# Rework of the decoder kernel's output tail (transposes, evacuation and stores split by column half), together with a longer lag for the low-part operands and a later place for the norm-factor broadcasts

A Trainium2 kernel in raw Bass, reviewed for correctness before it was run.

## The reference

~~~python
import jax
import jax.numpy as jnp
from jax import lax
import numpy as np
D_MODEL = 1024
BATCH = 1
SEQ = 1024
DEPTH = 2
N_MIXERS = 3
ROPE_THETA = 500000.0
EPS = 1e-6
BLOCK = 128
A_HEADS = 16
A_KV_HEADS = 4
A_HEAD_DIM = D_MODEL // A_HEADS
A_ROT_DIM = A_HEAD_DIM // 4
A_WINDOW = 128
B_CONV_WIDTH = 3
C_HEADS = 16
C_NOPE_DIM = 64
C_ROPE_DIM = 32
C_V_DIM = 64
C_Q_RANK = 384
C_KV_RANK = 256
D_FF = ((8 * D_MODEL + 767) // 768) * 256
N_LAYERS_A = (DEPTH + N_MIXERS - 1) // N_MIXERS
N_LAYERS_B = (DEPTH + N_MIXERS - 2) // N_MIXERS
N_LAYERS_C = DEPTH // N_MIXERS
kernel_name = 'hybrid_swa_sink_shortconv_mla_swiglu'
def rms_norm(x, g):
    xf = x.astype(jnp.float32)
    y = xf * lax.rsqrt(jnp.mean(xf * xf, axis=-1, keepdims=True) + EPS)
    return (y * g.astype(jnp.float32)).astype(x.dtype)
def rotate(x, pos):
    r = x.shape[-1]
    inv_freq = ROPE_THETA ** (-jnp.arange(0, r, 2, dtype=jnp.float32) / r)
    ang = pos.astype(jnp.float32)[:, :, None] * inv_freq
    cos = jnp.cos(ang)[:, :, None, :]
    sin = jnp.sin(ang)[:, :, None, :]
    x1, x2 = jnp.split(x.astype(jnp.float32), 2, axis=-1)
    out = jnp.concatenate([x1 * cos - x2 * sin, x2 * cos + x1 * sin], axis=-1)
    return out.astype(x.dtype)
def swa_sink_attention(h, pos, w_qkv, q_norm, k_norm, sinks, w_o):
    b, s, _ = h.shape
    hq, hkv, hd = A_HEADS, A_KV_HEADS, A_HEAD_DIM
    grp = hq // hkv
    nblk = s // BLOCK
    q, k, v = jnp.split(h @ w_qkv, [hq * hd, (hq + hkv) * hd], axis=-1)
    q = rms_norm(q.reshape(b, s, hq, hd), q_norm)
    k = rms_norm(k.reshape(b, s, hkv, hd), k_norm)
    v = v.reshape(b, s, hkv, hd)
    q = jnp.concatenate([rotate(q[..., :A_ROT_DIM], pos), q[..., A_ROT_DIM:]], axis=-1)
    k = jnp.concatenate([rotate(k[..., :A_ROT_DIM], pos), k[..., A_ROT_DIM:]], axis=-1)
    qb = q.reshape(b, nblk, BLOCK, hkv, grp, hd)
    kb = k.reshape(b, nblk, BLOCK, hkv, hd)
    vb = v.reshape(b, nblk, BLOCK, hkv, hd)
    pad = ((0, 0), (1, 0), (0, 0), (0, 0), (0, 0))
    kw = jnp.concatenate([jnp.pad(kb, pad)[:, :-1], kb], axis=2)
    vw = jnp.concatenate([jnp.pad(vb, pad)[:, :-1], vb], axis=2)
    scores = jnp.einsum('bnqkgd,bnjkd->bnkgqj', qb, kw).astype(jnp.float32) * (hd ** -0.5)
    qi = jnp.arange(BLOCK)[:, None]
    kj = jnp.arange(2 * BLOCK)[None, :]
    delta = qi + BLOCK - kj
    band = (delta >= 0) & (delta < A_WINDOW)
    has_prev = (jnp.arange(nblk) > 0)[:, None, None] | (kj >= BLOCK)[None]
    valid = band[None] & has_prev
    scores = jnp.where(valid[None, :, None, None], scores, -jnp.inf)
    sink = sinks.astype(jnp.float32).reshape(hkv, grp)[None, None, :, :, None, None]
    m = jnp.maximum(jnp.max(scores, axis=-1, keepdims=True), sink)
    p = jnp.exp(scores - m)
    p = p / (jnp.sum(p, axis=-1, keepdims=True) + jnp.exp(sink - m))
    o = jnp.einsum('bnkgqj,bnjkd->bnqkgd', p.astype(vw.dtype), vw)
    return o.reshape(b, s, hq * hd) @ w_o
def short_conv_mixer(h, w_in, conv_w, w_out):
    s = h.shape[1]
    b_gate, c_gate, u = jnp.split(h @ w_in, 3, axis=-1)
    z = c_gate * u
    zp = jnp.pad(z, ((0, 0), (B_CONV_WIDTH - 1, 0), (0, 0)))
    y = sum(conv_w[i] * zp[:, i:i + s] for i in range(B_CONV_WIDTH))
    return (b_gate * y) @ w_out
def mla_attention(h, pos, w_down, q_a_norm, kv_a_norm, w_q_up, w_kv_up, q_norm, k_norm, w_o):
    b, s, _ = h.shape
    nh = C_HEADS
    dqk = C_NOPE_DIM + C_ROPE_DIM
    nblk = s // BLOCK
    cq, ckv, k_rope = jnp.split(h @ w_down, [C_Q_RANK, C_Q_RANK + C_KV_RANK], axis=-1)
    cq = rms_norm(cq, q_a_norm)
    ckv = rms_norm(ckv, kv_a_norm)
    q = (cq @ w_q_up).reshape(b, s, nh, dqk)
    k_nope, v = jnp.split((ckv @ w_kv_up).reshape(b, s, nh, C_NOPE_DIM + C_V_DIM), [C_NOPE_DIM], axis=-1)
    k = jnp.concatenate([k_nope, jnp.broadcast_to(k_rope[:, :, None, :], (b, s, nh, C_ROPE_DIM))], axis=-1)
    q = rms_norm(q, q_norm)
    k = rms_norm(k, k_norm)
    q = jnp.concatenate([q[..., :C_NOPE_DIM], rotate(q[..., C_NOPE_DIM:], pos)], axis=-1)
    k = jnp.concatenate([k[..., :C_NOPE_DIM], rotate(k[..., C_NOPE_DIM:], pos)], axis=-1)
    scale = dqk ** -0.5
    kpos = jnp.arange(s)
    qblocks = jnp.moveaxis(q.reshape(b, nblk, BLOCK, nh, dqk), 1, 0)
    def block_attn(args):
        qblk, j = args
        sc = jnp.einsum('bqhd,bkhd->bhqk', qblk, k).astype(jnp.float32) * scale
        qpos = j * BLOCK + jnp.arange(BLOCK)
        sc = jnp.where(kpos[None, :] <= qpos[:, None], sc, -jnp.inf)
        p = jax.nn.softmax(sc, axis=-1)
        return jnp.einsum('bhqk,bkhd->bqhd', p.astype(v.dtype), v)
    o = lax.map(block_attn, (qblocks, jnp.arange(nblk)))
    o = jnp.moveaxis(o, 0, 1).reshape(b, s, nh * C_V_DIM)
    return o @ w_o
def swiglu_ffn(h, w_gate_up, w_down):
    gate, up = jnp.split(h @ w_gate_up, 2, axis=-1)
    return (jax.nn.silu(gate) * up) @ w_down
def _normal(key, shape, scale):
    return jax.random.normal(key, shape, jnp.float32) * scale
def setup_inputs(seed: int = 0) -> dict:
    key = jax.random.key(seed)
    ks = jax.random.split(key, 24)
    d = D_MODEL
    out_scale = (2 * DEPTH) ** -0.5
    qkv_width = (A_HEADS + 2 * A_KV_HEADS) * A_HEAD_DIM
    dqk = C_NOPE_DIM + C_ROPE_DIM
    return {
        'x': _normal(ks[0], (BATCH, SEQ, d), 1.0),
        'positions': jax.random.randint(ks[1], (BATCH, 1), 0, 4096, dtype=jnp.int32) + jnp.arange(SEQ, dtype=jnp.int32)[None, :],
        'mix_norm': 1.0 + _normal(ks[2], (DEPTH, d), 0.02),
        'ffn_norm': 1.0 + _normal(ks[3], (DEPTH, d), 0.02),
        'a_w_qkv': _normal(ks[4], (N_LAYERS_A, d, qkv_width), d ** -0.5),
        'a_q_norm': 1.0 + _normal(ks[5], (N_LAYERS_A, A_HEAD_DIM), 0.02),
        'a_k_norm': 1.0 + _normal(ks[6], (N_LAYERS_A, A_HEAD_DIM), 0.02),
        'a_sinks': _normal(ks[7], (N_LAYERS_A, A_HEADS), 0.5),
        'a_w_o': _normal(ks[8], (N_LAYERS_A, A_HEADS * A_HEAD_DIM, d), (A_HEADS * A_HEAD_DIM) ** -0.5 * out_scale),
        'b_w_in': _normal(ks[9], (N_LAYERS_B, d, 3 * d), d ** -0.5),
        'b_conv_w': _normal(ks[10], (N_LAYERS_B, B_CONV_WIDTH, d), B_CONV_WIDTH ** -0.5),
        'b_w_out': _normal(ks[11], (N_LAYERS_B, d, d), d ** -0.5 * out_scale),
        'c_w_down': _normal(ks[12], (N_LAYERS_C, d, C_Q_RANK + C_KV_RANK + C_ROPE_DIM), d ** -0.5),
        'c_q_a_norm': 1.0 + _normal(ks[13], (N_LAYERS_C, C_Q_RANK), 0.02),
        'c_kv_a_norm': 1.0 + _normal(ks[14], (N_LAYERS_C, C_KV_RANK), 0.02),
        'c_w_q_up': _normal(ks[15], (N_LAYERS_C, C_Q_RANK, C_HEADS * dqk), C_Q_RANK ** -0.5),
        'c_w_kv_up': _normal(ks[16], (N_LAYERS_C, C_KV_RANK, C_HEADS * (C_NOPE_DIM + C_V_DIM)), C_KV_RANK ** -0.5),
        'c_q_norm': 1.0 + _normal(ks[17], (N_LAYERS_C, dqk), 0.02),
        'c_k_norm': 1.0 + _normal(ks[18], (N_LAYERS_C, dqk), 0.02),
        'c_w_o': _normal(ks[19], (N_LAYERS_C, C_HEADS * C_V_DIM, d), (C_HEADS * C_V_DIM) ** -0.5 * out_scale),
        'f_w_gate_up': _normal(ks[20], (DEPTH, d, 2 * D_FF), d ** -0.5),
        'f_w_down': _normal(ks[21], (DEPTH, D_FF, d), D_FF ** -0.5 * out_scale),
    }
def reference(x, positions, mix_norm, ffn_norm, a_w_qkv, a_q_norm, a_k_norm, a_sinks, a_w_o, b_w_in, b_conv_w, b_w_out, c_w_down, c_q_a_norm, c_kv_a_norm, c_w_q_up, c_w_kv_up, c_q_norm, c_k_norm, c_w_o, f_w_gate_up, f_w_down):
    for i in range(DEPTH):
        kind = i % N_MIXERS
        j = i // N_MIXERS
        h = rms_norm(x, mix_norm[i])
        if kind == 0:
            y = swa_sink_attention(h, positions, a_w_qkv[j], a_q_norm[j], a_k_norm[j], a_sinks[j], a_w_o[j])
        elif kind == 1:
            y = short_conv_mixer(h, b_w_in[j], b_conv_w[j], b_w_out[j])
        else:
            y = mla_attention(h, positions, c_w_down[j], c_q_a_norm[j], c_kv_a_norm[j], c_w_q_up[j], c_w_kv_up[j], c_q_norm[j], c_k_norm[j], c_w_o[j])
        x = x + y
        h = rms_norm(x, ffn_norm[i])
        x = x + swiglu_ffn(h, f_w_gate_up[i], f_w_down[i])
    return x
_drawn_inputs = setup_inputs
def setup_inputs(seed=0):
    import zlib
    import numpy as np
    out = dict(_drawn_inputs(seed))
    spreads = {}
    factors = {'mix_norm': 3.528, 'ffn_norm': 4.784, 'a_q_norm': 8.0, 'a_k_norm': 8.0, 'a_sinks': 29.915}
    for name, (base, spread) in spreads.items():
        noise = np.random.default_rng([zlib.crc32(name.encode()), seed]).standard_normal(out[name].shape)
        drawn = base * np.exp(spread * noise) if base else spread * noise
        out[name] = jnp.asarray(drawn.astype(out[name].dtype))
    for name, factor in factors.items():
        out[name] = (out[name] * factor).astype(out[name].dtype)
    return out
~~~

## The kernel before

This version passed the check below.

Parts that the change does not touch are left out, as marked.

~~~python
import concourse.bass as bass
import numpy as np
from concourse import mybir
F32 = mybir.dt.float32
F32R = mybir.dt.float32r
I32 = mybir.dt.int32
ALU = mybir.AluOpType
ACT = mybir.ActivationFunctionType
AX_X = mybir.AxisListType.X
P = 128
D = 1024
S = 1024
KT = D // P
NBLK = S // P
HALF = 512
HB = HALF // P
EPS = 1e-6
FF = ((8 * D + 767) // 768) * 256
HQ, HKV, HD = 16, 4, 64
GRP = HQ // HKV
NQK = HQ + HKV
QKW = NQK * HD
QKVW = (HQ + 2 * HKV) * HD
ROT = HD // 4
THETA = 500000.0
CW = 3
PIECE = 1024
NEG = -1e30
AHEAD = 3
Q_PIECES = QKVW * D // P // PIECE
O_PIECES = D // P
F_CHUNKS = FF // P // 2
F_PER = 6
C_CHUNKS = D // P // 2
C_PER = 8
class Phase:
    def __init__(self, base, n, per, ring, stages, landed):
        self.base, self.n, self.per, self.ring, self.stages = base, n, per, ring, stages
        self.landed = list(landed)
        self.after = [v + (n // stages if s < stages else 0) for s, v in enumerate(landed)]
    def piece(self, c, j):
        return c * self.per + (self.base + j)
    def slot(self, j):
        return j % self.ring
    def stage(self, j):
        return j % self.stages
    def arrival(self, c, j):
        return c * (16 * (self.per // self.stages)) + 16 * (self.landed[j % self.stages] + j // self.stages + 1)
PH_Q = Phase(0, Q_PIECES, 4, 4, 4, [0, 0, 0, 0])
PH_O = Phase(PH_Q.base + PH_Q.n, O_PIECES, 4, 4, 4, PH_Q.after)
PH_F0 = Phase(PH_O.base + PH_O.n, F_CHUNKS * F_PER, F_PER, 6, 3, PH_O.after)
PH_C = Phase(PH_F0.base + PH_F0.n, C_CHUNKS * C_PER, C_PER, 4, 4, PH_F0.after)
PH_F1 = Phase(PH_C.base + PH_C.n, F_CHUNKS * F_PER, F_PER, 6, 3, PH_C.after)
PH_F = [PH_F0, PH_F1]
N_PIECES = PH_F1.base + PH_F1.n
D_O, D_F0 = 0, 16 * 4
D_C = D_F0 + 16 * F_CHUNKS
D_F1 = D_C + 16 * C_CHUNKS
D_F = [D_F0, D_F1]
T_F = [0, 2 * F_CHUNKS]
A_F = [0, 2 * F_CHUNKS + 2 * C_CHUNKS]
A_C = 2 * F_CHUNKS
U_C = 2 * 2 * F_CHUNKS
U_F = [0, 2 * F_CHUNKS + 2 * C_CHUNKS]
INV_FREQ = np.float32(THETA) ** (-np.arange(0, ROT, 2, dtype=np.float32) / np.float32(ROT))
ROUND = 1.5 * 2.0 ** 23
PI_IN = 3.1415925
C_ANGLES = 12
# ... lines 69 to 75 left out
TWO_PI = parts_of(2 * np.pi, 8, 4)
def pt_count(n, last):
    done = min(n, HKV) + 2 * max(n - HKV, 0)
    return done + (1 if n < HKV or not last else 2)
HEAD_GROUP = (0, 1, 2, None, 3)
HEAD_COLUMNS = (0, 0, 1, 2, 1)
HEADS_USED = (1, 2, 3, 5, 6)
ROUNDS = 6
ROUND_HEADS = (0, 1, 2, 3, 3, 4)
ROUND_TILE = (0, 1, 2, 4, 5, 3)
ROUND_ACT = (1, 4)
def round_count(b, i):
    mine = [r for r in range(ROUNDS) if (r in ROUND_ACT) == (i in ROUND_ACT)]
    return len(mine) * b + mine.index(i) + 1
def rounds_beside(s):
    b, g = s // HKV, s % HKV
    if s >= NBLK * HKV or (g and b + 1 == NBLK):
        return None, None
    return (((b, 5), None), ((b + 1, 0), (b + 1, 1)), ((b + 1, 2), None), ((b + 1, 3), (b + 1, 4)))[g]
O_SPLITS_HI = (NBLK * HKV - 2, NBLK * HKV - 1, NBLK * HKV)
O_SPLITS_LO = (NBLK * HKV - 2, NBLK * HKV - 1)
def heads_beside(s):
    b, g = s // HKV + 1, s % HKV
    if s < 0:
        return []
    return [(b, i) for i in ((0, 1), (2,), (3,), (4,))[g]] if b < NBLK else []
def round_bank(b, i):
    return i if b == 0 and i < 5 else 4
def score_bank(n, j):
    return 1 + (2 * n + j // 2) % 3
def split_ahead(split, eng, ph, c, j):
    split(eng, ph, c, j + AHEAD)
G_MIX, G_FFN, G_CONV, G_ROWS = 0, 2 * KT, 4 * KT, 4 * KT + CW * KT
def decoder_kernel(nc, ctx, t, out):
    KB = 1024
    base = (nc.sbuf_base + 127) // 128 * 128
    def sb(name, shape, dt, kb):
        return nc.alloc_sbuf_tensor_at(name, [P] + shape, dt, offset=int(base + kb * KB))
    X = sb("X", [KT, S], F32, 0)
    H = sb("H", [2, KT, S], F32R, 32)
    STG = sb("STG", [4, PIECE], F32, 96)
    WR = sb("WR", [6, 2, PIECE], F32R, 112)
    A = sb("A", [2, 2, S], F32R, 160)
    SG = sb("SG", [2, HALF], F32, 176)
    A32 = sb("A32", [2, HALF], F32, 180)
    BG = sb("BG", [S], F32, 144)
    CG = sb("CG", [S], F32, 148)
    ZC = sb("ZC", [CW - 1 + S], F32, 152)
    YC = sb("YC", [HALF], F32, 157)
    XN = sb("XN", [NBLK, D], F32, 144)
    QKV = sb("QKV", [NBLK, QKVW], F32, 144)
    QS = sb("QS", [24, P], F32R, 96)
    QT = sb("QT", [HQ, P], F32R, 112)
    KTT = sb("KTT", [2, HKV, 2, P], F32R, 120)
    PR = sb("PR", [2, GRP, 2 * P], F32, 128)
    PT = sb("PT", [2, 2, GRP * P], F32, 136)
    OT = sb("OT", [2, GRP * HD], F32, 108)
    SQ = sb("SQ", [2, HALF], F32, 192)
    ACC = sb("ACC", [2, HALF], F32, 184)
    DG = sb("DG", [2, HALF], F32, 188)
    RS = sb("RS", [2, HALF], F32, 200)
    NS = sb("NS", [12], F32, 204)
    IDN = sb("IDN", [P], F32, 206)
    ONE = sb("ONE", [P], F32, 206.5)
    GT = sb("GT", [G_ROWS], F32, 207)
    ASQ = sb("ASQ", [2, HALF], F32, 192)
    COS = sb("COS", [NBLK, ROT], F32, 196)
    SIN = sb("SIN", [NBLK, ROT], F32, 196.5)
    MASK = sb("MASK", [3 * P], F32, 197)
    GBC = sb("GBC", [2 * HD + HQ], F32, 198.5)
    RT = sb("RT", [HALF // HD, ROT], F32, 199.125)
    RU = sb("RU", [HALF // HD, ROT], F32, 199.625)
    SSQ = sb("SSQ", [3, NBLK, HALF // HD], F32, 200.125)
    RR = sb("RR", [3, NBLK, HALF // HD], F32, 200.875)
    MH = sb("MH", [HALF // HD], F32, 201.625)
    TOK = sb("TOK", [2, NBLK], F32, 201.75)
    STAT = sb("STAT", [3, 5, GRP], F32, 205.625)
    ANG = sb("ANG", [2, 2, NBLK * ROT // 2], F32, 202.25)
    POST = sb("POST", [NBLK], F32, 203.25)
    INVF = sb("INVF", [ROT // 2], F32, 203.375)
    ROWS = sb("ROWS", [2 * HD + HQ], F32, 203.5)
    POSI = sb("POSI", [P], I32, 204.125)
    POSF = sb("POSF", [P], F32, 204.625)
    GRAW = sb("GRAW", [P], F32, 205.125)
    OUTB = sb("OUTB", [NBLK, D], F32, 32)
    PS = nc.alloc_psum_tensor("PS", [P, 8, HALF], F32)
    def sem(name):
        return ctx.enter_context(nc.semaphore(name))
# ... lines 164 to 189 left out
    def angle(i):
        return ANG[:, 0, i, :].rearrange("p (b f) -> p b f", b=NBLK)
    def half(h):
        return slice(h * HALF, (h + 1) * HALF)
    def blk(b):
        return slice(b * P, (b + 1) * P)
    w_qkv, w_o = t["a_w_qkv"][0], t["a_w_o"][0]
# ... lines 197 to 199 left out
    def sync_program(sp):
        def load(ph, c, j, src, cols=None):
            p = ph.piece(c, j)
            if not isinstance(p, int) or p >= AHEAD:
                sp.wait_ge(w_split, p + (1 - AHEAD))
            dst = STG[:, ph.stage(j), :]
            if cols:
                dst = dst.rearrange("p (k n) -> p k n", n=cols)
            sp.dma_start(dst, src).then_inc(stg[ph.stage(j)], 16)
        def columns(w, at, n):
            return w[:, bass.ds(at, n)].rearrange("(k p) n -> p k n", p=P)
# ... lines 211 to 213 left out
        for b in range(NBLK):
            sp.dma_start(XN[:, b, :], x_dram[blk(b), :]).then_inc(s_x[b], 16)
            if b == 1:
                sp.dma_start(GRAW[0:2 * KT, :], t["mix_norm"].rearrange("l (k p) -> (l k) p", p=P)).then_inc(s_gain, 16)
                sp.dma_start(GRAW[G_FFN:G_CONV, :], t["ffn_norm"].rearrange("l (k p) -> (l k) p", p=P)).then_inc(s_gain, 16)
                sp.dma_start(GRAW[G_CONV:G_ROWS, :], t["b_conv_w"][0].rearrange("l (k p) -> (l k) p", p=P)).then_inc(s_gain, 16)
                sp.dma_start(POSI[0:NBLK, :], t["positions"][0].rearrange("(b p) -> b p", p=P)).then_inc(s_pos, 16)
                sp.dma_start(ROWS[0:1, 0:HD], t["a_q_norm"]).then_inc(s_row, 16)
                sp.dma_start(ROWS[0:1, HD:2 * HD], t["a_k_norm"]).then_inc(s_row, 16)
                sp.dma_start(ROWS[0:1, 2 * HD:2 * HD + HQ], t["a_sinks"]).then_inc(s_row, 16)
            if b == HB - 1:
                for j in range(AHEAD):
                    load_q(0, j)
        for n in range(AHEAD, Q_PIECES):
            load_q(n // 4, n % 4)
        sp.wait_ge(r_done, 6 * NBLK)
        for n in range(O_PIECES):
            if n == AHEAD:
                sp.wait_ge(o_tr, NBLK * HKV)
            load(PH_O, n // 4, n % 4, w_o[n * P:(n + 1) * P, :])
        def load_ffn(l):
            with sp.Fori(0, F_CHUNKS) as c:
                for j in range(2):
                    load(PH_F[l], c, 2 * j, columns(w_gu[l], c * (2 * P) + j * P, P), P)
                    load(PH_F[l], c, 2 * j + 1, columns(w_gu[l], c * (2 * P) + (FF + j * P), P), P)
                for j in range(2):
                    load(PH_F[l], c, 4 + j, w_dn[l][bass.ds(c * (2 * P) + j * P, P), :])
        load_ffn(0)
        with sp.Fori(0, C_CHUNKS) as c:
            for j in range(2):
                for i in range(3):
                    load(PH_C, c, 3 * j + i, columns(w_in, c * (2 * P) + (i * D + j * P), P), P)
            for j in range(2):
                load(PH_C, c, 6 + j, w_out[bass.ds(c * (2 * P) + j * P, P), :])
        load_ffn(1)
        for b in range(NBLK):
            sp.wait_ge(t_act, b + 1)
            sp.wait_ge(t_dve, b + 1)
            sp.dma_start(out_dram[blk(b), :], OUTB[:, b, :]).then_inc(s_out, 16)
        sp.wait_ge(s_out, 16 * NBLK)
    def split_hi(act, ph, c, j):
        p = ph.piece(c, j)
        act.wait_ge(stg[ph.stage(j)], ph.arrival(c, j))
        back = 4 if isinstance(c, int) and c == 0 and j < 6 else ph.ring
        if not isinstance(p, int) or p >= back:
            act.wait_ge(w_used, p - (back - 1))
        nc.scalar.activation(WR[:, ph.slot(j), 0, :], STG[:, ph.stage(j), :], ACT.Copy).then_inc(w_hi, 1)
    def split_lo(dve, ph, c, j):
        dve.wait_ge(w_hi, ph.piece(c, j) + 1)
        nc.vector.tensor_tensor(WR[:, ph.slot(j), 1, :], STG[:, ph.stage(j), :],
                                WR[:, ph.slot(j), 0, :].bitcast(F32), ALU.subtract).then_inc(w_split, 1)
    def gain(n, k):
        at = (G_FFN if n % 2 else G_MIX) + (n // 2) * KT + k
        return GT[:, at:at + 1]
    def operand_hi(act, n, h, k):
        nc.scalar.activation(H[:, 0, k, half(h)], X[:, k, half(h)], ACT.Copy, scale=gain(n, k)).then_inc(n_hi, 1)
    def operand_lo(dve, n, h, k):
        dve.wait_ge(n_hi, KT * (2 * n + h) + k + 1)
        nc.vector.scalar_tensor_tensor(H[:, 1, k, half(h)], X[:, k, half(h)], gain(n, k),
                                       H[:, 0, k, half(h)].bitcast(F32), ALU.mult, ALU.subtract).then_inc(n_lo, 1)
    def norm_square(act, n, h, m):
        i = 2 * (n - 1) + h
        if m == 0:
            if i >= 2:
                act.wait_ge(n_ss, i - 1)
            nc.scalar.activation(ACC[:, h, :], X[:, m, half(h)], ACT.Square).then_inc(n_sq, 1)
        else:
            slot = 7 * i + m - 1
            if slot >= 2:
                act.wait_ge(n_acc, slot - 1)
            nc.scalar.activation(SQ[:, slot % 2, :], X[:, m, half(h)], ACT.Square).then_inc(n_sq, 1)
    def norm_accumulate(pool, n, h):
        i = 2 * (n - 1) + h
# ... lines 287 to 291 left out
    def norm_root(pool, n, h):
        pool.wait_ge(n_v, 2 * (n - 1) + h + 1)
        nc.gpsimd.tensor_tensor(NS[:, 4:8], NS[:, 0:4], NS[:, 8:12], ALU.pow).then_inc(n_r, 1)
    def norm_sum(pe, n, h):
        i = 2 * (n - 1) + h
        pe.wait_ge(n_acc, 7 * (i + 1))
        if i:
            pe.wait_ge(n_v, i)
        for j in range(HB):
            mm = nc.tensor.matmul(PS[:, 6, j:j + 1], ACC[:, h, blk(j)], ONE[:, 0:1], start=True, stop=True)
        mm.then_inc(n_ss, 1)
    def norm_mean(dve, n, h):
        i = 2 * (n - 1) + h
# ... lines 305 to 308 left out
    def norm_diagonal(dve, n, h):
# ... lines 310 to 315 left out
        v.then_inc(n_dg, 1)
    def norm_spread(pe, n, h):
        i = 2 * (n - 1) + h
        pe.wait_ge(n_dg, i + 1)
        if i:
            pe.wait_ge(n_rs, i)
        nc.tensor.matmul(PS[:, 7, :], ONE[:], DG[:, h, :], start=True, stop=True).then_inc(n_bc, 1)
    def norm_take(act, n, h):
        act.wait_ge(n_bc, 2 * (n - 1) + h + 1)
        nc.scalar.activation(RS[:, h, :], PS[:, 7, :], ACT.Copy).then_inc(n_rs, 1)
    PASSES = ((0, 0), (0, 1), (1, 0))
    def tensor_program(pe):
        def constants():
            pe.wait_ge(s_one, 1)
            pe.wait_ge(s_gain, 48)
            nc.tensor.transpose(PS[:, 3, 0:G_ROWS], GRAW[0:G_ROWS, :], IDN[0:G_ROWS, 0:G_ROWS]).then_inc(c_bc, 1)
            pe.wait_ge(c_pos, 1)
            nc.tensor.transpose(PS[:, 2, 0:NBLK], POSF[0:NBLK, :], IDN[0:NBLK, 0:NBLK]).then_inc(c_bc, 1)
            pe.wait_ge(s_row, 48)
            nc.tensor.matmul(PS[:, 1, 0:2 * HD + HQ], ONE[0:1, :], ROWS[0:1, :], start=True, stop=True).then_inc(c_bc, 1)
        def transpose_x(b):
            pe.wait_ge(s_x[b], 16)
            for q in range(2):
# ... lines 339 to 341 left out
                for j in range(4):
                    mm = nc.tensor.transpose(PS[:, 4 + i % 4, blk(j)], XN[:, b, blk(4 * q + j)], IDN[:])
                mm.then_inc(x_tr, 1)
        pe.wait_ge(s_idn, 1)
        for b in range(HB):
# ... lines 347 to 352 left out
        def qkv_product(c, kp, b, normed=None):
# ... lines 354 to 361 left out
            if b == NBLK - 1:
                mm.then_inc(w_used, 1)
            elif kp == 3:
                mm.then_inc(q_done, 1)
        last = QKVW // HALF - 1
        for c in range(last):
# ... lines 368 to 381 left out
        def round_trip(b, i):
# ... lines 383 to 388 left out
            for j in range(4):
                mm = nc.tensor.transpose(PS[:, round_bank(b, i), blk(j)], QS[:, 4 * ROUND_TILE[i] + j, :].bitcast(F32), IDN[:])
            mm.then_inc(r_done, 1)
        for b in range(NBLK):
            if b == NBLK - 1:
# ... lines 394 to 396 left out
            for kp in range(4):
                if b == 0:
                    pe.wait_ge(w_split, PH_Q.piece(last, kp) + 1)
                qkv_product(last, kp, b)
        def scores(n):
# ... lines 402 to 405 left out
            for j in range(GRP):
# ... lines 407 to 409 left out
                for part in range(2):
                    k = KTT[:, part, g, :, :].rearrange("p s n -> p (s n)")[:, 0:width]
                    mm = nc.tensor.matmul(dst, QT[:, GRP * g + j, :], k, start=(part == 0), stop=(part == 1))
            mm.then_inc(a_sc, 1)
        def slots(b):
            return (0,) if b == 0 else (0, 1)
        def probs_transposed(n):
            pe.wait_ge(a_exp, n + 1)
            for s in slots(n // HKV):
                if n > (HKV - 1 if s else 0):
                    pe.wait_ge(a_pt_sb, pt_count(n - 1, s))
                for j in range(GRP):
                    mm = nc.tensor.transpose(PS[:, 5 + s, blk(j)], PR[:, n % 2, j, blk(s)], IDN[:])
                mm.then_inc(a_pt, 1)
        def values(n):
            b, g = n // HKV, n % HKV
# ... lines 426 to 428 left out
            for j in range(GRP):
                for s in slots(b):
                    of = b if s == b % 2 else b - 1
                    mm = nc.tensor.matmul(PS[:, 7, HD * j:HD * (j + 1)], PT[:, n % 2, s, blk(j)],
                                          QKV[:, of, QKW + HD * g:QKW + HD * (g + 1)],
                                          start=(s == 0), stop=(s == slots(b)[-1]))
            mm.then_inc(a_pv, 1)
        def out_transposed(n):
            pe.wait_ge(o_tok, n + 1)
            if n:
                pe.wait_ge(o_lo, n)
            for j in range(2):
                mm = nc.tensor.transpose(PS[:, 0, blk(j)], OT[:, n % 2, blk(j)], IDN[:])
            mm.then_inc(o_tr, 1)
        def add_product(ph, c, j0, d0, h, m, operand):
            i = HB * 2 * h + m
            d = c * 16 + (d0 + i)
            if not (isinstance(d, int) and d < 2):
                pe.wait_ge(add_done, d - 1)
            for j in range(2):
                for w, a in PASSES:
# ... lines 450 to 452 left out
            if i == 15:
                mm.then_inc(w_used, 2)
            else:
                mm.then_inc(d_done, 1)
        def o_product(c, h, m):
            add_product(PH_O, 0, 2 * c, D_O + 16 * c, h, m, lambda j, a, h: H[:, a, 2 * c + j, half(h)])
        n_groups = NBLK * HKV
        for n in range(-2, n_groups + 2):
            if n == 0:
                pe.wait_ge(q_act, 4 * (last + 1))
                pe.wait_ge(q_dve, 4 * (last + 1))
            if 0 <= n < n_groups:
                probs_transposed(n)
# ... lines 466 to 472 left out
            if n + 2 < n_groups:
                scores(n + 2)
            first, second = rounds_beside(n + 2)
            if first:
                round_trip(*first)
            if 0 <= n < n_groups:
                values(n)
            if second:
                round_trip(*second)
        def inner(j, a, h):
            return A[:, j, a, half(h)]
        def add_products(ph, c, j0, d0, tiles, norm=None, last=False):
            pe.wait_ge(w_split, ph.piece(c, j0 + 1) + 1)
            for h in range(2):
                pe.wait_ge(a_ready, c * 4 + (2 * tiles + 3 + h))
                for m in range(KT):
                    add_product(ph, c, j0, d0, h, m, inner)
                    if last and h == 1 and m % 2:
                        transpose_out(m // 2)
            if norm is not None:
                norm_sum(pe, norm, 0)
        def transpose_out(b):
            pe.wait_ge(add_done, D_F1 + 16 * F_CHUNKS - (0 if b >= HB else 8))
            for q in range(2):
                i = 2 * b + q
                if b < 2:
                    pe.wait_ge(mul_done if q else silu_done, 2 * (T_F[1] + 2 * F_CHUNKS))
                    pe.wait_ge(mul_done, 2 * (T_F[1] + 2 * F_CHUNKS))
                else:
                    pe.wait_ge(t_dve if q else t_act, b - 1)
                for j in range(4):
                    mm = nc.tensor.transpose(PS[:, i % 4, blk(j)], X[:, 4 * q + j, blk(b)], IDN[:])
                mm.then_inc(t_done, 1)
        for c in range(4):
            pe.wait_ge(w_split, PH_O.piece(0, 2 * c + 1) + 1)
            for h in range(2):
                if (c, h) == (0, 1):
                    pe.wait_ge(o_lo, n_groups)
                for m in range(2 if (c, h) == (0, 0) else 0, KT):
                    o_product(c, h, m)
        norm_sum(pe, 1, 0)
        def product(ph, c, j, h, bank, done, norm=None):
            for k in range(KT):
                if norm is not None:
                    pe.wait_ge(n_lo, KT * (2 * norm + h) + k + 1)
                for w, a in PASSES:
                    mm = nc.tensor.matmul(PS[:, bank, :], WR[:, ph.slot(j), w, blk(k)], H[:, a, k, half(h)],
                                          start=(k == 0 and (w, a) == (0, 0)), stop=(k == KT - 1 and (w, a) == (1, 0)))
            mm.then_inc(*((done, 1) if h == 0 else (w_used, 1)))
        def gate_up(l, c, norm=None):
            ph = PH_F[l]
            for j in range(2):
                order = [(u, h) for u in range(2) for h in range(2)]
                first = norm is not None and j == 0
                if first:
                    order = [(u, h) for h in range(2) for u in range(2)]
                for u, h in order:
                    if h == 0:
                        pe.wait_ge(w_split, ph.piece(c, 2 * j + u) + 1)
                    tile = c * 2 + (T_F[l] + j)
                    if not isinstance(tile, int) or tile:
                        pe.wait_ge(mul_done if u else silu_done, c * 4 + (2 * (T_F[l] + j) + h - 1))
                    product(ph, c, 2 * j + u, h, 2 * u + h, u_done if u else g_done, norm if first and u == 0 else None)
                    if first and (u, h) == (0, 0):
                        norm_sum(pe, norm, 1)
                        norm_spread(pe, norm, 0)
                    if first and (u, h) == (1, 0):
                        norm_spread(pe, norm, 1)
        def ffn(l, norm, last_norm):
            gate_up(l, 0, norm)
            add_products(PH_F[l], 0, 4, D_F[l], A_F[l])
            with pe.Fori(1, F_CHUNKS - 1) as c:
                gate_up(l, c)
                add_products(PH_F[l], c, 4, D_F[l], A_F[l])
            gate_up(l, F_CHUNKS - 1)
            add_products(PH_F[l], F_CHUNKS - 1, 4, D_F[l], A_F[l], last_norm, last=l == 1)
        ffn(0, 1, 2)
        def gated(c, norm=None):
            for j in range(2):
                order = [(i, h) for i in range(3) for h in range(2)]
                first = norm is not None and j == 0
                if first:
                    order = [(i, h) for h in range(2) for i in range(2)] + [(2, 0), (2, 1)]
                for i, h in order:
                    if h == 0:
                        pe.wait_ge(w_split, PH_C.piece(c, 3 * j + i) + 1)
                    start = not isinstance(c, int) or c > 0 or j > 0
                    if i == 2:
                        pe.wait_ge(bc_copied, c * 8 + (4 * j + h + 1))
                    elif i == 1 and start:
                        pe.wait_ge(bc_copied, c * 8 + (4 * j + h - 1))
                    elif start:
                        pe.wait_ge(z_done, c * 4 + (2 * j + h - 1))
                    product(PH_C, c, 3 * j + i, h, (0, 2, 0)[i] + h, (b_done, c_done, u_done)[i],
                            norm if first and i == 0 else None)
                    if first and (i, h) == (0, 0):
                        norm_sum(pe, norm, 1)
                        norm_spread(pe, norm, 0)
                    if first and (i, h) == (1, 0):
                        norm_spread(pe, norm, 1)
        gated(0, 2)
        add_products(PH_C, 0, 6, D_C, A_C)
        with pe.Fori(1, C_CHUNKS - 1) as c:
            gated(c)
            add_products(PH_C, c, 6, D_C, A_C)
        gated(C_CHUNKS - 1)
        add_products(PH_C, C_CHUNKS - 1, 6, D_C, A_C, 3)
        ffn(1, 3, None)
        for b in range(HB, NBLK):
            transpose_out(b)
    def scalar_program(act):
        def take_x(b):
            act.wait_ge(x_tr, 2 * b + 1)
            nc.scalar.activation(X[:, 0:4, blk(b)], PS[:, 4 + (2 * b) % 4, :].rearrange("p (k n) -> p k n", n=P),
                                 ACT.Copy).then_inc(x_act, 1)
        for b in range(HB):
            take_x(b)
        split_hi(act, PH_Q, 0, 0)
        act.wait_ge(s_gt_sb, 1)
        act.wait_ge(x_dve, HB)
        act.wait_ge(x_act, HB)
        for k in range(4):
            operand_hi(act, 0, 0, k)
# ... lines 596 to 687 left out
        def finished(norm, h, d0):
            for m in range(KT):
                act.wait_ge(add_done, d0 + KT * h + (KT if norm == 1 and m >= KT - 2 else m + 1))
                operand_hi(act, norm, h, m)
                norm_square(act, norm, h, m)
# ... lines 693 to 702 left out
        def silu(l, c, j, h):
            i = c * 4 + (2 * (T_F[l] + j) + h)
            act.wait_ge(g_scaled, i + 1)
            if not isinstance(i, int) or i >= 2:
                act.wait_ge(mul_done, i - 1)
            nc.scalar.activation(SG[:, h, :], PS[:, h, :], ACT.Silu).then_inc(silu_done, 1)
        def inner_hi_of(c, j, h, done, first):
            act.wait_ge(done, c * 4 + (first + 2 * j + h + 1))
            nc.scalar.activation(A[:, j, 0, half(h)], A32[:, h, :], ACT.Copy).then_inc(a_hi, 1)
        def ffn_chunk(l, c, norm=None, ahead=True):
            ph = PH_F[l]
# ... lines 714 to 735 left out
        def copy_gate(c, j, i, h):
# ... lines 737 to 740 left out
            act.wait_ge(a_ready, c * 4 + (2 * (A_C + j) + h - 1))
            nc.scalar.activation((BG, CG)[i][:, half(h)], PS[:, 2 * i + h, :], ACT.Copy).then_inc(bc_copied, 1)
        def conv_chunk(c, norm=None):
            for j in range(2):
# ... lines 745 to 751 left out
            split_ahead(split_hi, act, PH_C, c, 6)
            if norm is not None:
                finished(norm, 0, D_C + 16 * c)
                finished(norm, 1, D_C + 16 * c)
            split_ahead(split_hi, act, PH_C, c, 7)
            if norm is not None:
                norm_take(act, norm, 0)
                norm_take(act, norm, 1)
        with act.Fori(0, C_CHUNKS - 1) as c:
            conv_chunk(c)
        conv_chunk(C_CHUNKS - 1, norm=3)
        ffn_chunk(1, 0)
        with act.Fori(1, F_CHUNKS - 1) as c:
            ffn_chunk(1, c)
        ffn_chunk(1, F_CHUNKS - 1, ahead=False)
        for b in range(NBLK):
            act.wait_ge(t_done, 2 * b + 1)
            nc.scalar.activation(OUTB[:, b, 0:HALF], PS[:, (2 * b) % 4, :], ACT.Copy).then_inc(t_act, 1)
    def vector_program(dve):
        nc.vector.memset(ONE[:], 1.0).then_inc(s_one, 1)
        for f in range(ROT // 2):
            nc.vector.memset(INVF[:, f:f + 1], float(INV_FREQ[f])).then_inc(c_inv, 1)
        def take_x(b):
            dve.wait_ge(x_tr, 2 * b + 2)
            nc.vector.tensor_copy(X[:, 4:8, blk(b)],
                                  PS[:, 4 + (2 * b + 1) % 4, :].rearrange("p (k n) -> p k n", n=P)).then_inc(x_dve, 1)
        take_x(0)
        dve.wait_ge(s_pos, 16)
        nc.vector.tensor_copy(POSF[0:NBLK, :], POSI[0:NBLK, :]).then_inc(c_pos, 1)
# ... lines 781 to 910 left out
        def out_lo(n):
            b, g = n // HKV, n % HKV
            dve.wait_ge(o_hi, n + 1)
            nc.vector.tensor_tensor(H[:, 1, 2 * g:2 * g + 2, blk(b)], PS[:, 0, 0:2 * P].rearrange("p (k n) -> p k n", n=P),
                                    H[:, 0, 2 * g:2 * g + 2, blk(b)].bitcast(F32), ALU.subtract).then_inc(o_lo, 1)
        n_groups = NBLK * HKV
        dve.wait_ge(w_used, Q_PIECES)
# ... lines 918 to 922 left out
        dve.wait_ge(c_mask, 2)
        def add(ph, c, last, d0, h, m):
            i = KT * h + m
            if i == 15:
                dve.wait_ge(w_used, ph.piece(c, last) + 1)
            else:
                dve.wait_ge(d_done, c * 15 + (d0 // 16 * 15 + i + 1))
            nc.vector.tensor_tensor(X[:, m, half(h)], X[:, m, half(h)], PS[:, 4 + i % 2, :], ALU.add).then_inc(add_done, 1)
        for n in range(-2, n_groups + 2):
            for step in heads_beside(n + 1):
# ... lines 933 to 940 left out
                for m in range(2):
                    add(PH_O, 0, 1, D_O, 0, m)
            if n >= 2:
                out_lo(n - 2)
            for r in rounds_beside(n + 2):
                if r and r[1] not in ROUND_ACT:
                    take_round(*r)
            if 0 <= n < n_groups:
                inverses(n)
            if n in O_SPLITS_LO:
                split_lo(dve, PH_O, 0, O_SPLITS_LO.index(n))
        def adds(ph, c, last, d0, norm=None, begin=0, beside=()):
            for i in range(begin, 2 * KT + (2 if norm else 0)):
                if i < 2 * KT:
                    add(ph, c, last, d0, i // KT, i % KT)
                if norm and i >= 2:
                    operand_lo(dve, norm, (i - 2) // KT, (i - 2) % KT)
                for at, j in beside:
                    if at == i:
                        split_ahead(split_lo, dve, ph, c, j)
        def norm_factors(norm):
            for h in range(2):
                norm_mean(dve, norm, h)
                norm_diagonal(dve, norm, h)
        for c in range(4):
            adds(PH_O, 0, 2 * c + 1, D_O + 16 * c, norm=1 if c == 3 else None,
                 begin=0 if c else 2, beside=[(2, 2 * c - 1), (6, 2 * c)])
        split_ahead(split_lo, dve, PH_O, 0, 7)
        norm_factors(1)
        def inner_lo(c, j, h, tiles):
            dve.wait_ge(a_hi, c * 4 + (2 * (tiles + j) + h + 1))
            nc.vector.tensor_tensor(A[:, j, 1, half(h)], A32[:, h, :], A[:, j, 0, half(h)].bitcast(F32),
                                    ALU.subtract).then_inc(a_ready, 1)
        def scale_gate(l, c, j, h):
            if h == 0:
                dve.wait_ge(g_done, c * 2 + (T_F[l] + j + 1))
            else:
                dve.wait_ge(w_used, PH_F[l].piece(c, 2 * j) + 1)
            dve.wait_ge(n_rs, 4 * l + h + 1)
            nc.vector.tensor_tensor(PS[:, h, :], PS[:, h, :], RS[:, h, :], ALU.mult).then_inc(g_scaled, 1)
        def multiply(l, c, j, h):
# ... lines 982 to 988 left out
            if not isinstance(first, int) or first >= 2:
                dve.wait_ge(a_ready, first - 1)
            nc.vector.tensor_tensor(A32[:, h, :], SG[:, h, :], PS[:, 2 + h, :], ALU.mult).then_inc(mul_done, 1)
        def ffn_chunk(l, c, norm=None, ahead=True):
            ph = PH_F[l]
# ... lines 994 to 1018 left out
        def convolve(c, j, h, beside=lambda step: None):
            if h == 0:
                dve.wait_ge(u_done, c * 2 + (2 * F_CHUNKS + j + 1))
            else:
                dve.wait_ge(w_used, PH_C.piece(c, 3 * j + 2) + 1)
# ... lines 1024 to 1043 left out
            dve.wait_ge(a_ready, c * 4 + (2 * (A_C + j) + h - 1))
            nc.vector.tensor_tensor(A32[:, h, :], BG[:, half(h)], YC[:], ALU.mult).then_inc(y_done, 1)
        def conv_chunk(c, norm=None):
            for j in range(2):
                for i in range(3):
                    split_ahead(split_lo, dve, PH_C, c, 3 * j + i)
                for h in range(2):
                    def first_adds(step):
                        if (j, h) == (1, 1) and step >= 1:
                            add(PH_C, c, 7, D_C, 0, step - 1)
                    convolve(c, j, h, first_adds)
                    if (j, h) == (1, 1):
                        add(PH_C, c, 7, D_C, 0, 2)
                    inner_lo(c, j, h, A_C)
            if norm is not None:
                operand_lo(dve, norm, 0, 0)
            adds(PH_C, c, 7, D_C, norm, begin=3, beside=[(4, 6)])
            split_ahead(split_lo, dve, PH_C, c, 7)
            if norm is not None:
                norm_factors(norm)
        with dve.Fori(0, C_CHUNKS - 1) as c:
            conv_chunk(c)
        conv_chunk(C_CHUNKS - 1, norm=3)
        ffn_chunk(1, 0)
        with dve.Fori(1, F_CHUNKS - 1) as c:
            ffn_chunk(1, c)
        ffn_chunk(1, F_CHUNKS - 1, ahead=False)
        def take_out(b):
            dve.wait_ge(t_done, 2 * b + 2)
            nc.vector.tensor_copy(OUTB[:, b, HALF:D], PS[:, (2 * b + 1) % 4, :]).then_inc(t_dve, 1)
        for i in range(1, 2 * KT):
            add(PH_F1, F_CHUNKS - 1, 5, D_F1, i // KT, i % KT)
            if i > KT + 1 and i % 2 == 0:
                take_out((i - KT) // 2 - 1)
        for b in range(HB - 1, NBLK):
            take_out(b)
    def pool_program(pool):
        nc.gpsimd.memset(IDN[:], 0.0).then_inc(s_idn0, 1)
        pool.wait_ge(s_idn0, 1)
        nc.gpsimd.affine_select(out=IDN[:], in_=IDN[:], compare_op=ALU.not_equal, fill=1.0, base=0,
                                pattern=[[-1, P]], channel_multiplier=1).then_inc(s_idn, 1)
        nc.gpsimd.memset(MASK[:], 0.0).then_inc(c_mask0, 1)
        nc.gpsimd.memset(MH[:], -0.5).then_inc(c_mask0, 1)
        pool.wait_ge(c_mask0, 2)
        nc.gpsimd.affine_select(out=MASK[:, P:2 * P], in_=MASK[:, P:2 * P], compare_op=ALU.is_ge, fill=NEG, base=0,
                                pattern=[[-1, P]], channel_multiplier=1).then_inc(c_mask, 1)
        for at in (0, 2 * P):
# ... lines 1091 to 1152 left out
        def scale_silu(l):
            pool.wait_ge(n_rs, 4 * l + 2)
            with pool.Fori(0, 2 * F_CHUNKS) as i:
                for h in range(2):
                    pool.wait_ge(silu_done, i * 2 + (2 * T_F[l] + h + 1))
                    nc.gpsimd.tensor_tensor(SG[:, h, :], SG[:, h, :], RS[:, h, :], ALU.mult).then_inc(silu_scaled, 1)
        def scale_gated():
            pool.wait_ge(n_rs, 4)
            with pool.Fori(0, 2 * C_CHUNKS) as i:
                for h in range(2):
                    pool.wait_ge(bc_copied, i * 4 + (h + 1))
                    nc.gpsimd.tensor_tensor(BG[:, half(h)], BG[:, half(h)], RS[:, h, :], ALU.mult).then_inc(bc_scaled, 1)
                for h in range(2):
                    for twice in range(2):
                        pool.wait_ge(bc_scaled, i * 6 + (2 + 2 * h + twice))
                        if not twice:
                            pool.wait_ge(bc_copied, i * 4 + (h + 3))
                        nc.gpsimd.tensor_tensor(CG[:, half(h)], CG[:, half(h)], RS[:, h, :], ALU.mult).then_inc(bc_scaled, 1)
        both_halves(1)
        scale_silu(0)
# ... lines 1173 to 1182 left out
NAMES = ["x", "positions", "mix_norm", "ffn_norm", "a_w_qkv", "a_q_norm", "a_k_norm", "a_sinks", "a_w_o",
         "b_w_in", "b_conv_w", "b_w_out", "f_w_gate_up", "f_w_down"]
def kernel(**inputs):
# ... lines 1186 to 1190 left out
    for name in NAMES:
        a = np.ascontiguousarray(inputs[name])
        arrays["in_" + name] = a
        tensors[name] = nc.dram_tensor("in_" + name, a.shape, mybir.dt.from_np(a.dtype), kind="ExternalInput").ap()
    out = nc.dram_tensor("out_x", (1, S, D), F32, kind="ExternalOutput").ap()
# ... lines 1196 to 1199 left out
~~~

## The change

The change aims to shorten the stalls at the phase boundaries and at the end of the kernel. The output transposes are split by feature half, so the first feature half of the late token blocks can be transposed while the last residual adds are still running, and it is stored separately. The low-part operands follow the residual adds by `LAG = 4` steps instead of two, which keeps the Vector engine adding instead of waiting for the Scalar engine. On the Tensor engine the two norm-factor broadcasts move one product later, so their inputs are ready when they are reached.

~~~diff
--- before.py
+++ after.py
@@ -25,8 +25,9 @@
 THETA = 500000.0
 CW = 3
 PIECE = 1024
 NEG = -1e30
+LAG = 4
 AHEAD = 3
 Q_PIECES = QKVW * D // P // PIECE
 O_PIECES = D // P
 F_CHUNKS = FF // P // 2
@@ -98,8 +99,10 @@
     b, g = s // HKV + 1, s % HKV
     if s < 0:
         return []
     return [(b, i) for i in ((0, 1), (2,), (3,), (4,))[g]] if b < NBLK else []
+def out_count(b, q):
+    return 2 * b + q + 1 if b < HB else (2 + q) * HB + (b - HB) + 1
 def round_bank(b, i):
     return i if b == 0 and i < 5 else 4
 def score_bank(n, j):
     return 1 + (2 * n + j // 2) % 3
@@ -245,13 +248,17 @@
                     load(PH_C, c, 3 * j + i, columns(w_in, c * (2 * P) + (i * D + j * P), P), P)
             for j in range(2):
                 load(PH_C, c, 6 + j, w_out[bass.ds(c * (2 * P) + j * P, P), :])
         load_ffn(1)
-        for b in range(NBLK):
+        for b in range(HB):
             sp.wait_ge(t_act, b + 1)
             sp.wait_ge(t_dve, b + 1)
             sp.dma_start(out_dram[blk(b), :], OUTB[:, b, :]).then_inc(s_out, 16)
-        sp.wait_ge(s_out, 16 * NBLK)
+        for q, taken in enumerate((t_act, t_dve)):
+            for b in range(HB, NBLK):
+                sp.wait_ge(taken, b + 1)
+                sp.dma_start(out_dram[blk(b), half(q)], OUTB[:, b, half(q)]).then_inc(s_out, 16)
+        sp.wait_ge(s_out, 16 * (HB + 2 * (NBLK - HB)))
     def split_hi(act, ph, c, j):
         p = ph.piece(c, j)
         act.wait_ge(stg[ph.stage(j)], ph.arrival(c, j))
         back = 4 if isinstance(c, int) and c == 0 and j < 6 else ph.ring
@@ -486,24 +493,26 @@
             for h in range(2):
                 pe.wait_ge(a_ready, c * 4 + (2 * tiles + 3 + h))
                 for m in range(KT):
                     add_product(ph, c, j0, d0, h, m, inner)
-                    if last and h == 1 and m % 2:
-                        transpose_out(m // 2)
+                    if last and h == 1:
+                        if m < HB:
+                            transpose_out(m, 0)
+                            transpose_out(m, 1)
+                        else:
+                            transpose_out(m, 0)
             if norm is not None:
                 norm_sum(pe, norm, 0)
-        def transpose_out(b):
-            pe.wait_ge(add_done, D_F1 + 16 * F_CHUNKS - (0 if b >= HB else 8))
-            for q in range(2):
-                i = 2 * b + q
-                if b < 2:
-                    pe.wait_ge(mul_done if q else silu_done, 2 * (T_F[1] + 2 * F_CHUNKS))
-                    pe.wait_ge(mul_done, 2 * (T_F[1] + 2 * F_CHUNKS))
-                else:
-                    pe.wait_ge(t_dve if q else t_act, b - 1)
-                for j in range(4):
-                    mm = nc.tensor.transpose(PS[:, i % 4, blk(j)], X[:, 4 * q + j, blk(b)], IDN[:])
-                mm.then_inc(t_done, 1)
+        def transpose_out(b, q):
+            sums = 16 * F_CHUNKS - (8 if b < HB else 4 if q == 0 else 0)
+            pe.wait_ge(add_done, D_F1 + sums)
+            if b < 2:
+                pe.wait_ge(mul_done, 2 * (T_F[1] + 2 * F_CHUNKS))
+            else:
+                pe.wait_ge(t_dve if q else t_act, b - 1)
+            for j in range(4):
+                mm = nc.tensor.transpose(PS[:, (2 * b + q) % 4, blk(j)], X[:, 4 * q + j, blk(b)], IDN[:])
+            mm.then_inc(t_done, 1)
         for c in range(4):
             pe.wait_ge(w_split, PH_O.piece(0, 2 * c + 1) + 1)
             for h in range(2):
                 if (c, h) == (0, 1):
@@ -518,8 +527,15 @@
                 for w, a in PASSES:
                     mm = nc.tensor.matmul(PS[:, bank, :], WR[:, ph.slot(j), w, blk(k)], H[:, a, k, half(h)],
                                           start=(k == 0 and (w, a) == (0, 0)), stop=(k == KT - 1 and (w, a) == (1, 0)))
             mm.then_inc(*((done, 1) if h == 0 else (w_used, 1)))
+        def norm_beside(norm, i, h):
+            if (i, h) == (0, 0):
+                norm_sum(pe, norm, 1)
+            if (i, h) == (1, 0):
+                norm_spread(pe, norm, 0)
+            if (i, h) == (0, 1):
+                norm_spread(pe, norm, 1)
         def gate_up(l, c, norm=None):
             ph = PH_F[l]
             for j in range(2):
                 order = [(u, h) for u in range(2) for h in range(2)]
@@ -532,13 +548,10 @@
                     tile = c * 2 + (T_F[l] + j)
                     if not isinstance(tile, int) or tile:
                         pe.wait_ge(mul_done if u else silu_done, c * 4 + (2 * (T_F[l] + j) + h - 1))
                     product(ph, c, 2 * j + u, h, 2 * u + h, u_done if u else g_done, norm if first and u == 0 else None)
-                    if first and (u, h) == (0, 0):
-                        norm_sum(pe, norm, 1)
-                        norm_spread(pe, norm, 0)
-                    if first and (u, h) == (1, 0):
-                        norm_spread(pe, norm, 1)
+                    if first:
+                        norm_beside(norm, u, h)
         def ffn(l, norm, last_norm):
             gate_up(l, 0, norm)
             add_products(PH_F[l], 0, 4, D_F[l], A_F[l])
             with pe.Fori(1, F_CHUNKS - 1) as c:
@@ -564,13 +577,10 @@
                     elif start:
                         pe.wait_ge(z_done, c * 4 + (2 * j + h - 1))
                     product(PH_C, c, 3 * j + i, h, (0, 2, 0)[i] + h, (b_done, c_done, u_done)[i],
                             norm if first and i == 0 else None)
-                    if first and (i, h) == (0, 0):
-                        norm_sum(pe, norm, 1)
-                        norm_spread(pe, norm, 0)
-                    if first and (i, h) == (1, 0):
-                        norm_spread(pe, norm, 1)
+                    if first:
+                        norm_beside(norm, i, h)
         gated(0, 2)
         add_products(PH_C, 0, 6, D_C, A_C)
         with pe.Fori(1, C_CHUNKS - 1) as c:
             gated(c)
@@ -578,9 +588,9 @@
         gated(C_CHUNKS - 1)
         add_products(PH_C, C_CHUNKS - 1, 6, D_C, A_C, 3)
         ffn(1, 3, None)
         for b in range(HB, NBLK):
-            transpose_out(b)
+            transpose_out(b, 1)
     def scalar_program(act):
         def take_x(b):
             act.wait_ge(x_tr, 2 * b + 1)
             nc.scalar.activation(X[:, 0:4, blk(b)], PS[:, 4 + (2 * b) % 4, :].rearrange("p (k n) -> p k n", n=P),
@@ -764,9 +774,9 @@
         with act.Fori(1, F_CHUNKS - 1) as c:
             ffn_chunk(1, c)
         ffn_chunk(1, F_CHUNKS - 1, ahead=False)
         for b in range(NBLK):
-            act.wait_ge(t_done, 2 * b + 1)
+            act.wait_ge(t_done, out_count(b, 0))
             nc.scalar.activation(OUTB[:, b, 0:HALF], PS[:, (2 * b) % 4, :], ACT.Copy).then_inc(t_act, 1)
     def vector_program(dve):
         nc.vector.memset(ONE[:], 1.0).then_inc(s_one, 1)
         for f in range(ROT // 2):
@@ -949,13 +959,13 @@
                 inverses(n)
             if n in O_SPLITS_LO:
                 split_lo(dve, PH_O, 0, O_SPLITS_LO.index(n))
         def adds(ph, c, last, d0, norm=None, begin=0, beside=()):
-            for i in range(begin, 2 * KT + (2 if norm else 0)):
+            for i in range(begin, 2 * KT + (LAG if norm else 0)):
                 if i < 2 * KT:
                     add(ph, c, last, d0, i // KT, i % KT)
-                if norm and i >= 2:
-                    operand_lo(dve, norm, (i - 2) // KT, (i - 2) % KT)
+                if norm and i >= LAG:
+                    operand_lo(dve, norm, (i - LAG) // KT, (i - LAG) % KT)
                 for at, j in beside:
                     if at == i:
                         split_ahead(split_lo, dve, ph, c, j)
         def norm_factors(norm):
@@ -1054,10 +1064,8 @@
                     convolve(c, j, h, first_adds)
                     if (j, h) == (1, 1):
                         add(PH_C, c, 7, D_C, 0, 2)
                     inner_lo(c, j, h, A_C)
-            if norm is not None:
-                operand_lo(dve, norm, 0, 0)
             adds(PH_C, c, 7, D_C, norm, begin=3, beside=[(4, 6)])
             split_ahead(split_lo, dve, PH_C, c, 7)
             if norm is not None:
                 norm_factors(norm)
@@ -1068,15 +1076,15 @@
         with dve.Fori(1, F_CHUNKS - 1) as c:
             ffn_chunk(1, c)
         ffn_chunk(1, F_CHUNKS - 1, ahead=False)
         def take_out(b):
-            dve.wait_ge(t_done, 2 * b + 2)
+            dve.wait_ge(t_done, out_count(b, 1))
             nc.vector.tensor_copy(OUTB[:, b, HALF:D], PS[:, (2 * b + 1) % 4, :]).then_inc(t_dve, 1)
         for i in range(1, 2 * KT):
             add(PH_F1, F_CHUNKS - 1, 5, D_F1, i // KT, i % KT)
-            if i > KT + 1 and i % 2 == 0:
-                take_out((i - KT) // 2 - 1)
-        for b in range(HB - 1, NBLK):
+            if KT < i <= KT + HB:
+                take_out(i - KT - 1)
+        for b in range(HB, NBLK):
             take_out(b)
     def pool_program(pool):
         nc.gpsimd.memset(IDN[:], 0.0).then_inc(s_idn0, 1)
         pool.wait_ge(s_idn0, 1)
~~~

## The check

The check is the build for the chip, then a run in the instruction-level simulator with its race detector on. The run must end, and the outputs must be finite and agree with the reference within bounds. The ways it can end:

A. it passes
B. a data race: two accesses to the same memory (SBUF, PSUM or DRAM) that nothing orders, a PSUM bank conflict among them
C. a semaphore race: a wait that different increments can meet, or an increment or clear that is not ordered with a wait and can change what the wait sees
D. deadlock or hang: instructions wait on each other for ever, whether the build finds the cycle, the simulator stops, or the run times out
E. NaN or inf turns up in an output or on the way
F. wrong values: finite, but they differ from the reference by more than the check allows
G. a read of memory that was never written or still holds another tile's data, or an access out of bounds
H. the build refuses the kernel: no space, an operand or instruction that the hardware rules do not allow, or a check of the builder such as low-precision accumulation
I. the chip stops the program with an error

## The review, before the run

**Output transposes, order against counts.** In the last chunk PE issues (0,0),(0,1),…,(3,0),(3,1) after the h=1 products m=0..3. It then issues (4,0),(5,0),(6,0),(7,0) after m=4..7, and (4,1)..(7,1) at the end. `t_done` therefore reads 1..8, 9..12, 13..16. `out_count` gives 2b+q+1 for b<4, 9..12 for q=0 and 13..16 for q=1, which matches. Only PE increments `t_done`, in order.

**X read against the adds.** `add_done` ends at D_F1+176.
- Blocks 0-3 lie in half 0 and wait for 168, which is all eight half-0 adds.
- For b≥4, q=0 reads X tiles 0..3 of half 1 and waits for 172, which is adds i=8..11.
- q=1 waits for 176.
- The adds still running at 172 write tiles 4..7, which are other bytes.

**Banks 0-3 in the tail.** Transpose (b,q) uses bank `(2 * b + q) % 4`. Its previous user is (b-2,q), taken by ACT for q=0 or DVE for q=1. The wait `t_dve if q else t_act, b - 1` covers exactly that, also in the new order: (6,0) reuses bank 0 after `t_act`≥5, and (6,1) reuses bank 1 after `t_dve`≥5. For b<2, `mul_done`≥88 is kept. The dropped `silu_done` wait was redundant: the multiply consumes SG, and the earlier version already guarded bank 1 with `mul_done` alone.

**Cycle between PE and DVE in the tail.** DVE runs add 9, take 0, add 10, take 1, add 11, take 2, add 12, take 3, adds 13-15, takes 4-7.
- take 0 needs `t_done` 2, issued after product 8.
- (2,1) needs take 0, which needs product 9.
- (3,1) needs take 1, which needs product 10.
- (4,0) needs add 11, which needs product 11 and take 1. Both precede it.
- take 3 needs `t_done` 8, issued before product 12.
- (4,1) needs take 2 and add 15.

No cycle exists.

**Stores.** There are four full blocks and eight half blocks, so 12 DMAs and 192 = `16 * (HB + 2 * (NBLK - HB))`. `half(0)` is ACT's part of OUTB and `half(1)` is DVE's, each behind its own counter. The DRAM ranges are disjoint and complete. OUTB lies over H, and every write to it follows a `t_done` that comes after the last gate/up product.

**LAG.** For O chunk 3 (`begin=0`), i runs 0..19 and operand_lo covers 0..15 once. In the conv chunk (`begin=3`) i runs 3..19, and i=4 gives operand 0. Removing the explicit `operand_lo(dve, norm, 0, 0)` is therefore required and avoids a double count of `n_lo`. The FFN chunk's body is not shown. The tail's `range(1, 2 * KT)` after `ahead=False` indicates one add done early, so begin=1, which is also covered.

Only PE's next-phase products use `n_lo`, and those follow all add products, so the delay closes no loop. In norm 1, H tiles 6-7 are still read by the o products. `operand_hi` waits for all eight adds of that half, and operand_lo waits for `n_hi`, so the order holds.

**Norm broadcasts.** The new order is product (0,0), sum 1, product (1,0), spread 0, product (0,1), spread 1.
- Product (1,0) needs weight piece 1, split before `norm_factors`.
- Product (0,1) needs half-1 `n_lo`, finished by DVE before `norm_factors`.
- For l=1 the bank waits are `silu_done`/`mul_done` 43 and 44, and layer 0 already reached 44. In the conv case `start` is false.
- Spread 1 waits `n_rs`≥i, which is ACT's take of spread 0.
- In the visible conv path, ACT has only one split between `finished` and the takes, and it waits for an earlier `w_used` value.
- In both phases (2,0) or tile j=1 needs only pieces split earlier, or work that follows spread 1.
- Banks 6 and 7 keep the `n_v` and `n_rs` guards.

**Numerics and build.** The arithmetic is unchanged. The fp32 transposes fill all 512 columns before a bank is read. No new buffer or semaphore appears.

Least trust: the elided Vector and Scalar FFN chunk bodies, where the lag and the split order meet. The old version's passing and the loosened position of operand_lo support them.

Chances: A 89, B 3, C 1, D 4, E 0.5, F 1.5, G 0.5, H 0.5, I 0.
Forecast: A

## The result

The version passed the check.

## Which parts matter

Each of these was run through the same check:

- the change without its part at lines 249 to 253 (from `for b in range(NBLK):`) of the kernel before: passed the check
- the change without its part at lines 768 to 957 (from `act.wait_ge(t_done, 2 * b + 1)`) of the kernel before: deadlocked ("DeadlockException: Deadlock detected! / simulate(): machine quiescent with 13 timeline(s) still parked — deadlock: /   core 0 I-1001: parked on SemWait { wait: SyncWait { sync_type: semaphore, id: 133, ant_name: Some("n_rs"), wait_mode: sem_ge_imm, wait_value: Some(6), wait_reg: None }, receive_overhead_ns: 8 }")

## Why

**Lag against start index.** This pair carries the most weight. In the last conv chunk `adds(PH_C, c, 7, D_C, norm, begin=3, ...)` starts at i=3, and `if norm and i >= LAG` issues operand i-4. Index 0 therefore comes at i=4, and the range ends at 19, so indices 0..15 come once each. So the explicit `operand_lo(dve, norm, 0, 0)` is no longer needed, and kept it would issue index 0 twice.

The run without lines 768 to 957 shows the other side. It keeps the removal but restores the lag of 2. At i=3 the first operand is index 1, so index 0 is never issued and norm 3 gives 15 increments of `n_lo` instead of 16.

In code order, Vector finishes those operands in `conv_chunk` and goes on to `norm_factors`. PE, in the next phase, reaches product (0,1), whose last wait is `KT * (2 * norm + h) + k + 1` = 8·7+8 = 64. The count stops at 63 and nothing later raises it. `norm_spread(pe, norm, 1)` stands behind that product, so `n_rs` stops at 5.

The reported wait for `n_rs` at 6 fits `pool.wait_ge(n_rs, 4 * l + 2)` with l=1. The hang is a missing increment, not a cycle. That part also restores the old Scalar `t_done` wait, but by count this does not hang: block 5 would wait for 11 instead of 10 and block 7 for 15 instead of 12, all of which still arrive. The report also points to the start of FFN 1, before the tail.

Keeping the explicit call together with LAG = 4 would put `n_lo` one ahead, so the waits of norm 3 after the first would be met one operand early (not run). Whether PE could then read a low-part tile too early would rest on its other waits, such as those for `add_done` and `n_dg`.

**Norm broadcasts.** `norm_beside` gives product (0,0), sum 1, product (1,0), spread 0, product (0,1), spread 1. Product (1,0) needs weight piece 1. `split_ahead(split_lo, dve, PH_C, c, 7)` already splits piece 2 of the next phase before `norm_factors`. Product (0,1) waits for low-part operands issued before `norm_factors`. Neither waits for a spread that comes after it.

**Numbering of `t_done`.** PE issues 1..8 for blocks 0 to 3, 9..12 for q=0 of blocks 4 to 7, and 13..16 for q=1. `out_count` gives the same numbers. Had Vector kept `2 * b + 2`, block 4 would pass at 10 and could read bank 1 before transpose (4,1), number 13, had written it (not run).

**X against the last adds.** For q=0 and b≥4 the wait is D_F1+172, which covers adds 8..11 on tiles 0..3 of half 1. Adds 12..15 write tiles 4..7. With a constant of 8 there, transpose (4,0) could run beside add 11, because the wait of product 12 before it covers the adds up to 10 (not run).

**Bank reuse and cycles.** `pe.wait_ge(t_dve if q else t_act, b - 1)` waits for the take of block b-2 in the same half, which is the bank's previous reader. Vector's take 3 follows add 12 and needs `t_done` 8, issued before product 12. Transpose (4,0) needs add 11, which stands before take 2.

**Stores.** The change without lines 249 to 253 also passed, so whole-row and split stores are both correct behind `t_act` and `t_dve`. The split form makes 12 DMAs, and the last wait is 192.

**Not settled.** The FFN chunk's body is left out. Its start index is inferred from the tail's range, and the pass agrees with it. The report names one wait of the thirteen parked timelines; PE's place follows from the counts. No timing is shown, so the gain in speed is open.

## On a chip

The pass leaves timing and speed on the chip open; nothing shown measures either. The Trainium skill's PSUM page says that engines meeting in one bank and quadrant raise an error and can give wrong data, so on a chip the tail rests on waits such as those for `t_act`, `t_dve`, `t_done`, `mul_done`, `d_done` and `add_done`, which by the code keep products, transposes, takes and adds apart.

## The review in hindsight

The review forecast a pass and was right. The deciding step was to count the conv chunk with its start index: "In the conv chunk (`begin=3`) i runs 3..19, and i=4 gives operand 0. Removing the explicit `operand_lo(dve, norm, 0, 0)` is therefore required". The deadlocked run confirms that the removal needs the longer lag.

The review gave only one direction of that coupling, the double count of `n_lo` if the call stayed. It did not say that the removal with a lag of 2 drops operand 0 and leaves PE waiting for 64 at a count of 63.

It placed least trust in the left-out FFN chunk bodies, while the run that hung turns on lines that are visible. Its start index of 1 for the FFN chunk is an inference from the tail's `range(1, 2 * KT)`. It marked this as such, and the pass agrees with it.

The `t_done` counts, the 172 bound against tiles 0..3 and the walk through takes and adds were worked out with numbers and closed the tail without a gap.

## What to carry to other kernels

When the lag of a software-pipelined loop changes, count the delayed steps for every start index the loop is called with. A call made by hand to cover a skipped index is right for one pairing of lag and start index, and it must be checked again whenever either changes. When instructions are reissued in another order, number the semaphore increments afresh and compare them with every wait. A wait that ends up late may cost time, or hang if its count can no longer arrive, while one that ends up early can read old data.
